# A change to a kernel

A Trainium2 kernel in Tile for eight cores. Each change is traced through the code before it is run; then its result is given, and at the end why.

## The reference

~~~python
import math
import jax, jax.numpy as jnp
from jax import lax
import numpy as np
D_MODEL = 2048
BATCH = 1
SEQ = 256
DEPTH = 1
CHUNK = 64
D_MIX = 2 * D_MODEL
SSD_WIDTH = D_MIX // 2
SBA_WIDTH = D_MIX - SSD_WIDTH
SSD_HEAD_DIM = 64
SSD_HEADS = SSD_WIDTH // SSD_HEAD_DIM
SSD_GROUPS = 4
SSD_STATE = 128
SSD_CONV = 4
SBA_HEAD_DIM = 128
SBA_HEADS = SBA_WIDTH // SBA_HEAD_DIM
Q_BLOCK = 128
EPS = 1e-6
CONV_DIM = SSD_WIDTH + 2 * SSD_GROUPS * SSD_STATE
IN_SPLITS = (
    SSD_WIDTH,
    SSD_WIDTH + CONV_DIM,
    SSD_WIDTH + CONV_DIM + SSD_HEADS,
    SSD_WIDTH + CONV_DIM + SSD_HEADS + SBA_WIDTH,
    SSD_WIDTH + CONV_DIM + SSD_HEADS + 2 * SBA_WIDTH,
    SSD_WIDTH + CONV_DIM + SSD_HEADS + 3 * SBA_WIDTH,
)
IN_COLS = SSD_WIDTH + CONV_DIM + SSD_HEADS + 4 * SBA_WIDTH
kernel_name = "hybrid_ssd_stickbreaking_parallel_heads"
def rmsnorm(x, w):
    xf = x.astype(jnp.float32)
    y = xf * lax.rsqrt(jnp.mean(xf * xf, axis=-1, keepdims=True) + EPS)
    return (y * w.astype(jnp.float32)).astype(x.dtype)
def causal_depthwise_conv(u, w, b):
    k_taps = w.shape[0]
    seq = u.shape[1]
    up = jnp.pad(u, ((0, 0), (k_taps - 1, 0), (0, 0)))
    out = b
    for j in range(k_taps):
        out = out + w[j] * up[:, j:j + seq]
    return out
def ssd_chunked_scan(x, dt, a_head, bm, cm):
    bsz, seq, n_heads, hd = x.shape
    g, n = bm.shape[2], bm.shape[3]
    r = n_heads // g
    nc = seq // CHUNK
    xs = (x.astype(jnp.float32) * dt[..., None]).reshape(bsz, nc, CHUNK, g, r, hd)
    da = (dt * a_head).reshape(bsz, nc, CHUNK, g, r).transpose(0, 3, 4, 1, 2)
    bc = bm.astype(jnp.float32).reshape(bsz, nc, CHUNK, g, n)
    cc = cm.astype(jnp.float32).reshape(bsz, nc, CHUNK, g, n)
    a_cum = jnp.cumsum(da, axis=-1)
    tri = jnp.tril(jnp.ones((CHUNK, CHUNK), dtype=bool))
    seg = a_cum[..., :, None] - a_cum[..., None, :]
    decay_in = jnp.exp(jnp.where(tri, seg, -jnp.inf))
    cb = jnp.einsum('bclgn,bcsgn->bgcls', cc, bc)
    y_diag = jnp.einsum('bgcls,bgrcls,bcsgrp->bclgrp', cb, decay_in, xs)
    decay_states = jnp.exp(a_cum[..., -1:] - a_cum)
    states = jnp.einsum('bclgn,bgrcl,bclgrp->cbgrpn', bc, decay_states, xs)
    chunk_decay = jnp.exp(a_cum[..., -1]).transpose(3, 0, 1, 2)
    def step(h, inp):
        s_c, d_c = inp
        return h * d_c[..., None, None] + s_c, h
    _, prev = lax.scan(step, jnp.zeros(states.shape[1:], jnp.float32), (states, chunk_decay))
    y_off = jnp.einsum('bclgn,cbgrpn,bgrcl->bclgrp', cc, prev, jnp.exp(a_cum))
    return (y_diag + y_off).reshape(bsz, seq, n_heads * hd)
def stick_breaking_attention(q, k, v):
    bsz, n_heads, seq, hd = q.shape
    n_blocks = seq // Q_BLOCK
    scale = 1.0 / math.sqrt(hd)
    kf = k.astype(jnp.float32)
    vf = v.astype(jnp.float32)
    key_pos = jnp.arange(seq)
    def block(i):
        start = i * Q_BLOCK
        qb = lax.dynamic_slice_in_dim(q, start, Q_BLOCK, axis=2).astype(jnp.float32)
        z = jnp.einsum('bhqd,bhkd->bhqk', qb, kf) * scale
        qpos = start + jnp.arange(Q_BLOCK)
        earlier = key_pos[None, :] < qpos[:, None]
        log_keep = jnp.where(earlier, jax.nn.log_sigmoid(-z), 0.0)
        later_sum = lax.cumsum(log_keep, axis=3, reverse=True) - log_keep
        weight = jnp.where(earlier, jnp.exp(jax.nn.log_sigmoid(z) + later_sum), 0.0)
        return jnp.einsum('bhqk,bhkd->bhqd', weight, vf)
    out = lax.map(block, jnp.arange(n_blocks))
    return out.transpose(1, 0, 3, 2, 4).reshape(bsz, seq, n_heads * hd)
def hybrid_layer(x, norm_w, w_in, conv_w, conv_b, dt_bias, a_log, d_skip, ssd_norm_w, w_out):
    bsz, seq, _ = x.shape
    h = rmsnorm(x, norm_w)
    proj = h @ w_in
    z, xbc, dt_raw, q, k, v, g = jnp.split(proj, IN_SPLITS, axis=-1)
    xbc = jax.nn.silu(causal_depthwise_conv(xbc, conv_w, conv_b))
    gn = SSD_GROUPS * SSD_STATE
    xs, bm, cm = jnp.split(xbc, (SSD_WIDTH, SSD_WIDTH + gn), axis=-1)
    xs = xs.reshape(bsz, seq, SSD_HEADS, SSD_HEAD_DIM)
    bm = bm.reshape(bsz, seq, SSD_GROUPS, SSD_STATE)
    cm = cm.reshape(bsz, seq, SSD_GROUPS, SSD_STATE)
    dt = jax.nn.softplus(dt_raw.astype(jnp.float32) + dt_bias.astype(jnp.float32))
    a_head = -jnp.exp(a_log.astype(jnp.float32))
    y = ssd_chunked_scan(xs, dt, a_head, bm, cm)
    y = y + (d_skip.astype(jnp.float32)[:, None] * xs.astype(jnp.float32)).reshape(bsz, seq, SSD_WIDTH)
    yg = (y * jax.nn.silu(z.astype(jnp.float32))).reshape(bsz, seq, SSD_GROUPS, SSD_WIDTH // SSD_GROUPS)
    yg = yg * lax.rsqrt(jnp.mean(yg * yg, axis=-1, keepdims=True) + EPS)
    y_ssd = yg.reshape(bsz, seq, SSD_WIDTH) * ssd_norm_w.astype(jnp.float32)
    def heads(t):
        return t.reshape(bsz, seq, SBA_HEADS, SBA_HEAD_DIM).transpose(0, 2, 1, 3)
    o = stick_breaking_attention(heads(q), heads(k), heads(v))
    y_sba = o * jax.nn.silu(g.astype(jnp.float32))
    mix = jnp.concatenate([y_ssd, y_sba], axis=-1).astype(x.dtype)
    return x + mix @ w_out
def setup_float32(seed: int = 0) -> dict:
    key = jax.random.key(0)
    ks = jax.random.split(key, 12)
    f32 = jnp.float32
    x = jax.random.normal(ks[0], (BATCH, SEQ, D_MODEL), f32)
    norm_w = 1.0 + 0.02 * jax.random.normal(ks[1], (DEPTH, D_MODEL), f32)
    w_in = jax.random.normal(ks[2], (DEPTH, D_MODEL, IN_COLS), f32) * D_MODEL ** -0.5
    conv_w = jax.random.normal(ks[3], (DEPTH, SSD_CONV, CONV_DIM), f32) * SSD_CONV ** -0.5
    conv_b = 0.02 * jax.random.normal(ks[4], (DEPTH, CONV_DIM), f32)
    dt0 = jnp.exp(jax.random.uniform(ks[5], (DEPTH, SSD_HEADS), f32,
                                     math.log(1e-3), math.log(1e-1)))
    dt_bias = dt0 + jnp.log(-jnp.expm1(-dt0))
    a_log = jnp.log(jax.random.uniform(ks[6], (DEPTH, SSD_HEADS), f32, 1.0, 16.0))
    d_skip = 1.0 + 0.02 * jax.random.normal(ks[7], (DEPTH, SSD_HEADS), f32)
    ssd_norm_w = 1.0 + 0.02 * jax.random.normal(ks[8], (DEPTH, SSD_WIDTH), f32)
    w_out = jax.random.normal(ks[9], (DEPTH, D_MIX, D_MODEL), f32) * D_MIX ** -0.5
    final_norm_w = 1.0 + 0.02 * jax.random.normal(ks[10], (D_MODEL,), f32)
    return {"x": x, "norm_w": norm_w, "w_in": w_in, "conv_w": conv_w, "conv_b": conv_b,
            "dt_bias": dt_bias, "a_log": a_log, "d_skip": d_skip, "ssd_norm_w": ssd_norm_w,
            "w_out": w_out, "final_norm_w": final_norm_w}
def reference_float32(x, norm_w, w_in, conv_w, conv_b, dt_bias, a_log, d_skip, ssd_norm_w, w_out, final_norm_w):
    h = x
    for i in range(DEPTH):
        h = hybrid_layer(h, norm_w[i], w_in[i], conv_w[i], conv_b[i], dt_bias[i], a_log[i],
                         d_skip[i], ssd_norm_w[i], w_out[i])
    return rmsnorm(h, final_norm_w)
_drawn_inputs = setup_float32
def setup_float32(seed=0):
    import zlib
    import numpy as np
    out = dict(_drawn_inputs(seed))
    spreads = {}
    factors = {'norm_w': 2.933,
     'conv_b': 10.174,
     'd_skip': 61.008,
     'ssd_norm_w': 21.825,
     'final_norm_w': 8.18}
    for name, (base, spread) in spreads.items():
        noise = np.random.default_rng([zlib.crc32(name.encode()), seed]).standard_normal(out[name].shape)
        drawn = base * np.exp(spread * noise) if base else spread * noise
        out[name] = __import__('jax').numpy.asarray(drawn.astype(out[name].dtype))
    for name, factor in factors.items():
        out[name] = (out[name] * factor).astype(out[name].dtype)
    return out
def setup_inputs():
    return {k: jnp.asarray(v).astype(jnp.bfloat16) for k, v in setup_float32(0).items()}
def reference(**inputs):
    out = reference_float32(**{k: v.astype(jnp.float32) for k, v in inputs.items()})
    return jax.tree.map(lambda v: v.astype(jnp.bfloat16), out)
~~~

## The kernel

This version passes the check below.

~~~python
import concourse.bass as bass
import concourse.tile as tile
from concourse import mybir
from contextlib import ExitStack
BF = mybir.dt.bfloat16
F32 = mybir.dt.float32
ACT = mybir.ActivationFunctionType
ALU = mybir.AluOpType
ENG = mybir.EngineType
ALL = [list(range(8))]
EPS = 1e-6
D = 2048
NEG = -1e30
O_Z, O_X, O_B, O_C, O_DT, O_Q, O_K, O_V, O_G = (
    0, 2048, 4096, 4608, 5120, 5152, 7200, 9248, 11296)
def input_shard_spec():
    return {}
def kernel(tc, ins, outs):
    nc = tc.nc
    x, w_in, w_out = ins["x"], ins["w_in"], ins["w_out"]
    out = outs[0]
    V, S, G, P = nc.vector, nc.scalar, nc.gpsimd, nc.tensor
    with ExitStack() as es:
        cst = es.enter_context(tc.tile_pool(name="cst", bufs=1))
        wp = es.enter_context(tc.tile_pool(name="wp", bufs=1))
        sb = es.enter_context(tc.tile_pool(name="sb", bufs=1))
        rot = es.enter_context(tc.tile_pool(name="rot", bufs=2))
        pmm = es.enter_context(tc.tile_pool(name="pmm", bufs=3, space=bass.MemoryType.PSUM))
        pat = es.enter_context(tc.tile_pool(name="pat", bufs=3, space=bass.MemoryType.PSUM))
        psm = es.enter_context(tc.tile_pool(name="psm", bufs=2, space=bass.MemoryType.PSUM))
        def MM(out, lhsT, rhs, start, stop):
            P.matmul(out=out, lhsT=lhsT, rhs=rhs, start=start, stop=stop, skip_group_check=True)
        ident = cst.tile([128, 128], BF, name="ident")
        G.memset(ident[:], 1.0)
        G.affine_select(out=ident[:], in_=ident[:], pattern=[[-1, 128]], compare_op=ALU.is_equal, fill=0.0, base=0, channel_multiplier=1)
        ones = cst.tile([128, 128], BF, name="ones")
        V.memset(ones[:], 1.0)
        epst = cst.tile([128, 1], F32, name="epst")
        V.memset(epst[:], EPS)
        S.preload_act_table_set("natural_log_exp_and_others")
        onef = cst.tile([128, 128], F32, name="onef")
        G.memset(onef[:], 1.0)
        half = cst.tile([1, 2, 128], BF, name="half")
        G.memset(half[:], 0.0)
        G.memset(half[:, 0, 0:64], 1.0)
        G.memset(half[:, 1, 64:128], 1.0)
        xt = [sb.tile([128, D], BF, name=f"x{i}") for i in range(2)]
        nwr = cst.tile([16, 128], BF, name="nwr")
        fwr = cst.tile([8, 256], BF, name="fwr")
        S.dma_start(out=nwr[:], in_=ins["norm_w"][0, :].rearrange("(k p) -> k p", p=128))
        for i in range(2):
            for c in range(2):
                nc.sync.dma_start(out=xt[i][:, 1024 * c:1024 * c + 1024], in_=x[0, i * 128:i * 128 + 128, 1024 * c:1024 * c + 1024])
        S.dma_start(out=fwr[:], in_=ins["final_norm_w"].rearrange("(j c) -> j c", j=8))
        pall = cst.tile([6, 3072], BF, name="pall")
        hall = cst.tile([1, 96], BF, name="hall")
        G.dma_start(out=hall[:, 0:32], in_=ins["dt_bias"][:, :])
        G.dma_start(out=hall[:, 32:64], in_=ins["a_log"][:, :])
        G.dma_start(out=hall[:, 64:96], in_=ins["d_skip"][:, :])
        G.dma_start(out=pall[0:4, :], in_=ins["conv_w"][0])
        G.dma_start(out=pall[4:5, :], in_=ins["conv_b"][:, :])
        G.dma_start(out=pall[5:6, 0:2048], in_=ins["ssd_norm_w"][:, :])
        pid = nc.partition_id()
        grp = pid // 2
        wr = w_in[0].rearrange("(k p) c -> p k c", p=128)
        def wload(name, base, n, width, pieces=1, t=None):
            t = wp.tile([128, 16, width], BF, name=name) if t is None else t
            q = 16 // pieces
            for p in range(pieces):
                nc.sync.dma_start(out=t[:, q * p:q * p + q, 0:width], in_=wr[:, q * p:q * p + q, bass.ds(n * width + base, width)])
            return t
        wx = wload("wx", O_X, pid, 256, 4)
        wvd = wp.tile([128, 16, 260], BF, name="wvd")
        nc.sync.dma_start(out=wvd[:, :, 256:260], in_=wr[:, :, bass.ds(pid * 4 + O_DT, 4)])
        wload("wv", O_V, pid, 256, 2, wvd)
        wb = wload("wb", O_B, grp, 128)
        wc = wload("wc", O_C, grp, 128)
        wq = wload("wq", O_Q, pid, 256)
        wk = wload("wk", O_K, pid, 256)
        wz = wload("wz", O_Z, pid, 256)
        wg = wload("wg", O_G, pid, 256)
        wo = wp.tile([128, 4, D], BF, name="wo")
        wor = w_out[0]
        nc.sync.dma_start(out=wo[:, 0:2, :], in_=wor[bass.ds(pid * 256, 256), :].rearrange("(k p) c -> p k c", p=128))
        nc.sync.dma_start(out=wo[:, 2:4, :], in_=wor[bass.ds(pid * 256 + 2048, 256), :].rearrange("(k p) c -> p k c", p=128))
        xres = []
        for i in range(2):
            t = cst.tile([128, 256], BF, name=f"xres{i}")
            nc.sync.dma_start(out=t[:], in_=x[0, bass.ds(pid * 16 + i * 128, 16), :].rearrange("t (j c) -> (t j) c", j=8))
            xres.append(t)
        hT = sb.tile([128, 16, 256], BF, name="hT")
        nw = cst.tile([128, 16], F32, name="nw")
        ss = sb.tile([128, 2, 2], F32, name="ss")
        rs = sb.tile([128, 2], F32, name="rs")
        junk = sb.tile([128, 1024], BF, name="junk")
        junk2 = sb.tile([128, 1024], BF, name="junk2")
        wm = pmm.tile([128, 512], F32, name="wm", tag="pmm")
        def spare(n):
            for _ in range(n):
                MM(wm[:, 0:128], ones[:], ones[:], True, True)
        v_sb = sb.tile([128, 2, 256], BF, name="v")
        dtr = sb.tile([128, 2, 4], F32, name="dtr")
        RB = sb.tile([128, 256], F32, name="RB")
        diag = sb.tile([128, 2, 128], F32, name="diag")
        hrow = cst.tile([1, 12], BF, name="hrow")
        prow = cst.tile([6, 512], BF, name="prow")
        pp = cst.tile([128, 4, 8], F32, name="pp")
        hpar = cst.tile([128, 16], F32, name="hpar")
        aexp = cst.tile([128, 4], F32, name="aexp")
        def proj(w, c0, ps):
            for k in range(16):
                MM(ps, w[:, k, c0:c0 + 128], hT[:, k, :], k == 0, k == 15)
        def ptile(name):
            return pmm.tile([128, 512], F32, name=name, tag="pmm")
        def square(i, kk, eng):
            src = xt[i][:, kk * 1024:kk * 1024 + 1024]
            if eng is S:
                S.activation(out=junk[:], in_=src, func=ACT.Square, accum_out=ss[:, i, kk:kk + 1])
            else:
                V.scalar_tensor_tensor(out=junk2[:], in0=src, scalar=1.0, in1=src, op0=ALU.mult, op1=ALU.mult, accum_out=ss[:, i, kk:kk + 1])
        def scaled(i, kk, tp, eng):
            if eng is S:
                for k in range(8):
                    S.activation(out=hT[:, kk * 8 + k, i * 128:(i + 1) * 128], in_=tp[:, k, :], func=ACT.Identity, scale=nw[:, kk * 8 + k:kk * 8 + k + 1])
            else:
                V.tensor_tensor(out=hT[:, kk * 8:kk * 8 + 8, i * 128:(i + 1) * 128], in0=tp[:], in1=nw[:, kk * 8:kk * 8 + 8].unsqueeze(2).to_broadcast([128, 8, 128]), op=ALU.mult)
        with tc.manual_schedule(engines={ENG.PE, ENG.Activation, ENG.DVE}):
            spare(24)
            pt = psm.tile([128, 64], BF, name="pt", tag="psm")
            P.transpose(out=pt[:, 0:16], in_=nwr[:], identity=ident[0:16, 0:16])
            V.tensor_copy(out=nw[:], in_=pt[:, 0:16])
            square(0, 0, S)
            square(0, 1, S)
            tps = {}
            for i in range(2):
                for kk in range(2):
                    pool, tag = (pmm, "pmm") if i == kk == 1 else (pat, "pat")
                    tp = pool.tile([128, 8, 128], BF, name="tp", tag=tag)
                    for k in range(8):
                        P.transpose(out=tp[:, k, :], in_=xt[i][:, (kk * 8 + k) * 128:(kk * 8 + k + 1) * 128], identity=ident[:])
                    spare((2, 2, 2, 6)[2 * i + kk])
                    tps[i, kk] = tp
            scaled(0, 1, tps[0, 1], S)
            scaled(0, 0, tps[0, 0], V)
            scaled(1, 0, tps[1, 0], V)
            scaled(1, 1, tps[1, 1], V)
            square(1, 0, S)
            square(1, 1, V)
            V.tensor_tensor(out=rs[:], in0=ss[:, :, 0], in1=ss[:, :, 1], op=ALU.add)
            S.activation(out=rs[:], in_=rs[:], func=ACT.Ln, scale=1.0 / D, bias=epst[:])
            S.activation(out=rs[:], in_=rs[:], func=ACT.Exp, scale=-0.5)
            px = []
            for n in range(2):
                ps = ptile("px")
                proj(wx, 128 * n, ps[:, 0:256])
                px.append(ps)
            for i in range(2):
                V.tensor_scalar(out=diag[:, i, :], in0=ident[:], scalar1=rs[:, i:i + 1], scalar2=None, op0=ALU.mult)
            rbp = psm.tile([128, 256], F32, name="rbp", tag="psm")
            MM(rbp[:], onef[:], diag[:].rearrange("p i t -> p (i t)"), True, True)
            S.copy(out=RB[:], in_=rbp[:])
            V.tensor_copy(out=hrow[:].rearrange("p (a h) -> p a h", a=3), in_=hall[:].rearrange("p (a h) -> p a h", a=3)[:, :, bass.ds(pid * 4, 4)])
            V.tensor_copy(out=prow[:, 0:256], in_=pall[:, bass.ds(pid * 256, 256)])
            V.tensor_copy(out=prow[0:5, 256:512].rearrange("j (b c) -> j b c", b=2), in_=pall[0:5, 2048:3072].rearrange("j (b c) -> j b c", b=2)[:, :, bass.ds(grp * 128, 128)])
            pt2 = psm.tile([128, 4, 8], BF, name="pt2", tag="psm")
            for n in range(4):
                r = 6 if n < 2 else 5
                P.transpose(out=pt2[:, n, 0:r], in_=prow[0:r, 128 * n:128 * n + 128], identity=ident[0:r, 0:r])
            V.tensor_copy(out=pp[:, :, 0:5], in_=pt2[:, :, 0:5])
            V.tensor_copy(out=pp[:, 0:2, 5:6], in_=pt2[:, 0:2, 5:6])
            hp = psm.tile([128, 16], F32, name="hp", tag="psm")
            dsk = hrow[:, 8:12].rearrange("p (j h) -> p h j", h=2)
            MM(hp[:, 0:12], ones[0:1, :], hrow[:], True, False)
            MM(hp[:, 12:14], half[:, 0, :], dsk[:, 0, :], False, False)
            MM(hp[:, 12:14], half[:, 1, :], dsk[:, 1, :], False, True)
            V.tensor_copy(out=hpar[:, 0:14], in_=hp[:, 0:14])
            S.activation(out=aexp[:], in_=hpar[:, 4:8], func=ACT.Exp)
            for i in range(2):
                pv = ptile("pv")
                for k in range(16):
                    MM(pv[:, 0:260], hT[:, k, i * 128:(i + 1) * 128], wvd[:, k, :], k == 0, k == 15)
                S.activation(out=v_sb[:, i, :], in_=pv[:, 0:256], func=ACT.Identity, scale=rs[:, i:i + 1])
                V.scalar_tensor_tensor(out=dtr[:, i, :], in0=pv[:, 256:260], scalar=rs[:, i:i + 1], in1=hpar[:, 0:4], op0=ALU.mult, op1=ALU.add)
        none = cst.tile([128, 128], BF, name="none")
        G.memset(none[:], -1.0)
        U = cst.tile([128, 256], BF, name="U")
        G.memset(U[:], 1.0)
        G.affine_select(out=U[:], in_=U[:], pattern=[[1, 256]], compare_op=ALU.is_ge, fill=0.0, base=0, channel_multiplier=-1)
        Un = cst.tile([128, 128], BF, name="Un")
        G.memset(Un[:], -1.0)
        G.affine_select(out=Un[:], in_=Un[:], pattern=[[1, 128]], compare_op=ALU.is_ge, fill=0.0, base=0, channel_multiplier=-1)
        daw = sb.tile([128, 2, 2, 96], BF, name="daw")
        G.memset(daw[:], 0.0)
        selh = cst.tile([96, 4, 128], BF, name="selh")
        G.memset(selh[:], 0.0)
        for c in range(3):
            G.affine_select(out=selh[:], in_=selh[:], pattern=[[-1, 4], [0, 128]], compare_op=ALU.not_equal, fill=1.0, base=-32 * c, channel_multiplier=1)
        mssd = cst.tile([128, 128], BF, name="mssd")
        G.memset(mssd[:], 0.0)
        G.affine_select(out=mssd[:], in_=mssd[:], pattern=[[1, 128]], compare_op=ALU.is_ge, fill=NEG, base=0, channel_multiplier=-1)
        xp = sb.tile([128, 2, 2, 2, 128], BF, name="xp")
        G.memset(xp[:], 0.0)
        msba = cst.tile([128, 128], BF, name="msba")
        G.memset(msba[:], 0.0)
        G.affine_select(out=msba[:], in_=msba[:], pattern=[[1, 128]], compare_op=ALU.is_gt, fill=NEG, base=0, channel_multiplier=-1)
        Lneg = cst.tile([128, 128], BF, name="Lneg")
        G.memset(Lneg[:], -1.0)
        G.affine_select(out=Lneg[:], in_=Lneg[:], pattern=[[-1, 128]], compare_op=ALU.is_ge, fill=0.0, base=0, channel_multiplier=1)
        sel = cst.tile([128, 8, 16, 8], BF, name="sel")
        G.memset(sel[:], 0.0)
        s16 = cst.tile([128, 16], BF, name="s16")
        G.memset(s16[:], 0.0)
        for r in range(8):
            G.affine_select(out=s16[:], in_=s16[:], pattern=[[-1, 16]], compare_op=ALU.not_equal, fill=1.0, base=-16 * r, channel_multiplier=1)
        for j in range(8):
            G.tensor_copy(out=sel[:, j, :, j], in_=s16[:])
        gsum = cst.tile([128, 16, 8], F32, name="gsum")
        G.memset(gsum[:], 1.0)
        G.affine_select(out=gsum[:], in_=gsum[:], pattern=[[-8, 16], [0, 8]], compare_op=ALU.is_ge, fill=0.0, base=0, channel_multiplier=1)
        G.affine_select(out=gsum[:], in_=gsum[:], pattern=[[8, 16], [0, 8]], compare_op=ALU.is_ge, fill=0.0, base=7, channel_multiplier=-1)
        self8 = cst.tile([8, 16, 8], BF, name="self8")
        G.memset(self8[:], 1.0)
        G.affine_select(out=self8[:], in_=self8[:], pattern=[[0, 16], [-1, 8]], compare_op=ALU.is_equal, fill=0.0, base=0, channel_multiplier=1)
        pm8 = cst.tile([8, 8], F32, name="pm8")
        G.memset(pm8[:], 1.0)
        G.affine_select(out=pm8[:], in_=pm8[:], pattern=[[-2, 4], [0, 2]], compare_op=ALU.is_ge, fill=0.0, base=0, channel_multiplier=1)
        G.affine_select(out=pm8[:], in_=pm8[:], pattern=[[2, 4], [0, 2]], compare_op=ALU.is_ge, fill=0.0, base=1, channel_multiplier=-1)
        pmask = cst.tile([8, 128], F32, name="pmask")
        G.tensor_copy(out=pmask[:], in_=pm8[:, bass.ds(pid, 1)].to_broadcast([8, 128]))
        sqall = sb.tile([8, 256], F32, name="sqall")
        part = [sb.tile([128, D], BF, name=f"part{i}") for i in range(2)]
        recv = [sb.tile([128, D], BF, name=f"recv{i}") for i in range(2)]
        fin = [sb.tile([128, 8, 256], BF, name=f"fin{i}") for i in range(2)]
        cc = es.enter_context(tc.collective(replica_groups=ALL, shared_outs=[sqall[:], recv[0][:], recv[1][:], fin[0][:], fin[1][:]], sems=7))
        def sigmoid(dst, src):
            V.tensor_scalar(out=dst, in0=src, scalar1=-40.0, scalar2=None, op0=ALU.max)
            S.activation(out=dst, in_=dst, func=ACT.Exp, scale=-1.0)
            S.activation(out=dst, in_=dst, func=ACT.Ln, bias=1.0)
            S.activation(out=dst, in_=dst, func=ACT.Exp, scale=-1.0)
        class Proj:
            def __init__(self, name, w, c0):
                self.ps, self.w, self.c0, self.k = ptile(name), w, c0, 0
            def go(self, n=16):
                for k in range(self.k, min(16, self.k + n)):
                    MM(self.ps[:, 0:256], self.w[:, k, self.c0:self.c0 + 128], hT[:, k, :], k == 0, k == 15)
                self.k += n
                return self.ps
        xbc = sb.tile([128, 4, 256], BF, name="xbc")
        def conv(ps, n):
            ux = rot.tile([128, 256], F32, name="ux")
            V.tensor_tensor(out=ux[:], in0=ps[:, 0:256], in1=RB[:], op=ALU.mult)
            acc = rot.tile([128, 256], F32, name="acc")
            S.activation(out=acc[:], in_=ux[:], func=ACT.Identity, scale=pp[:, n, 3:4], bias=pp[:, n, 4:5])
            for j in (2, 1, 0):
                sh = 3 - j
                V.scalar_tensor_tensor(out=acc[:, sh:256], in0=ux[:, 0:256 - sh], scalar=pp[:, n, j:j + 1], in1=acc[:, sh:256], op0=ALU.mult, op1=ALU.add)
            sx = rot.tile([128, 256], F32, name="sx")
            sigmoid(sx[:], acc[:])
            V.tensor_tensor(out=xbc[:, n, :], in0=acc[:], in1=sx[:], op=ALU.mult)
        dt_ = sb.tile([128, 2, 4], F32, name="dt_")
        def time_steps():
            dab = sb.tile([128, 2, 4], F32, name="dab")
            S.activation(out=dab[:], in_=dtr[:], func=ACT.Abs)
            S.activation(out=dab[:], in_=dab[:], func=ACT.Exp, scale=-1.0)
            S.activation(out=dab[:], in_=dab[:], func=ACT.Ln, bias=1.0)
            V.scalar_tensor_tensor(out=dt_[:], in0=dtr[:], scalar=0.0, in1=dab[:], op0=ALU.max, op1=ALU.add)
            da = sb.tile([128, 2, 4], F32, name="da")
            V.scalar_tensor_tensor(out=da[:], in0=dt_[:], scalar=-1.0, in1=aexp[:].unsqueeze(1).to_broadcast([128, 2, 4]), op0=ALU.mult, op1=ALU.mult)
            for c in range(3):
                V.tensor_copy(out=daw[:, 0, :, 32 * c:32 * c + 4], in_=da[:])
            dlo = sb.tile([128, 2, 4], F32, name="dlo")
            V.tensor_tensor(out=dlo[:], in0=da[:], in1=daw[:, 0, :, 0:4], op=ALU.subtract)
            for c in range(3):
                V.tensor_copy(out=daw[:, 1, :, 32 * c:32 * c + 4], in_=dlo[:])
        cut = sb.tile([96, 256], BF, name="cut")
        ncum = sb.tile([128, 8], F32, name="ncum")
        def running_sums():
            cup = psm.tile([96, 256], F32, name="cup", tag="psm")
            ncp = psm.tile([128, 8], F32, name="ncp", tag="psm")
            for u in range(2):
                MM(cup[:], daw[:, u, 0, :], U[:], u == 0, False)
                MM(cup[:, 128:256], daw[:, u, 1, :], U[:, 0:128], False, u == 1)
            for u in range(2):
                MM(ncp[:, 0:4], Un[:], daw[:, u, 0, 0:4], u == 0, False)
                MM(ncp[:, 4:8], Un[:], daw[:, u, 1, 0:4], False, False)
                MM(ncp[:, 4:8], none[:], daw[:, u, 0, 0:4], False, u == 1)
            cur = sb.tile([96, 256], F32, name="cur")
            S.copy(out=cut[:], in_=cup[:])
            V.tensor_tensor(out=cur[:], in0=cup[:], in1=cut[:], op=ALU.subtract)
            S.copy(out=cut[32:64, :], in_=cur[32:64, :])
            S.copy(out=cut[64:96, :], in_=cur[64:96, :])
            V.tensor_tensor(out=cut[64:96, :], in0=cur[64:96, :], in1=cut[64:96, :], op=ALU.subtract)
            V.tensor_copy(out=ncum[:], in_=ncp[:])
        def x_token_major():
            for b in range(2):
                tp = psm.tile([128, 2, 128], BF, name="xtp", tag="psm")
                for n in range(2):
                    P.transpose(out=tp[:, n, :], in_=xbc[:, n, b * 128:(b + 1) * 128], identity=ident[:])
                for h in range(4):
                    pr, hh = h // 2, h % 2
                    V.tensor_scalar(out=xp[:, b, pr, hh, 64 * hh:64 * hh + 64], in0=tp[:, pr, 64 * hh:64 * hh + 64], scalar1=dt_[:, b, h:h + 1], scalar2=None, op0=ALU.mult)
        decs = []
        def decay(h):
            sg = pat.tile([128, 384], F32, name="sg", tag="pat")
            MM(sg[:, 0:256], selh[:, h, :], cut[:], True, False)
            MM(sg[:, 256:384], selh[:, h, :], cut[:, 128:256], False, False)
            MM(sg[:, 0:128], ident[:], mssd[:], False, False)
            MM(sg[:, 256:384], ident[:], mssd[:], False, True)
            dec = sb.tile([128, 384], BF, name=f"dec{h}")
            S.activation(out=dec[:, 0:256], in_=sg[:, 0:256], func=ACT.Exp, bias=ncum[:, h:h + 1])
            S.activation(out=dec[:, 256:384], in_=sg[:, 256:384], func=ACT.Exp, bias=ncum[:, 4 + h:5 + h])
            decs.append(dec)
        cbm = sb.tile([128, 384], BF, name="cbm")
        ms = []
        def c_times_b():
            cbp = psm.tile([128, 384], F32, name="cbp", tag="psm")
            MM(cbp[:, 0:256], xbc[:, 2, 0:128], xbc[:, 3, :], True, False)
            MM(cbp[:, 256:384], xbc[:, 2, 128:256], xbc[:, 3, 128:256], False, True)
            S.copy(out=cbm[:], in_=cbp[:])
            for h in range(4):
                dec = decs[h]
                m = sb.tile([128, 384], BF, name=f"m{h}")
                V.tensor_tensor(out=m[:], in0=dec[:], in1=cbm[:], op=ALU.mult)
                ms.append(m)
        yps, yts = [], []
        def ssd_out(h):
            pr, hh = h // 2, h % 2
            if hh == 0:
                yps.append(pat.tile([128, 256], F32, name="yp", tag="pat"))
            yp, m = yps[pr], ms[h]
            MM(yp[:], xp[:, 0, pr, hh, :], m[:, 0:256], hh == 0, False)
            MM(yp[:, 128:256], xp[:, 1, pr, hh, :], m[:, 256:384], False, hh == 1)
            if hh == 1:
                yt = sb.tile([128, 256], F32, name=f"yt{pr}")
                V.scalar_tensor_tensor(out=yt[:], in0=xbc[:, pr, :], scalar=hpar[:, 12 + pr:13 + pr], in1=yp[:], op0=ALU.mult, op1=ALU.add)
                yts.append(yt)
        qk = sb.tile([128, 2, 2, 256], BF, name="qk")
        def to_qk(ps, s_, n):
            V.scalar_tensor_tensor(out=qk[:, s_, n, :], in0=ps[:, 0:256], scalar=(128.0 ** -0.5 if s_ == 0 else 1.0), in1=RB[:], op0=ALU.mult, op1=ALU.mult)
        zs, sphs, osb = [], [], []
        def scores(h):
            z = pat.tile([128, 384], F32, name="z", tag="pat")
            MM(z[:, 0:256], qk[:, 1, h, 0:128], qk[:, 0, h, :], True, False)
            MM(z[:, 256:384], qk[:, 1, h, 128:256], qk[:, 0, h, 128:256], False, False)
            MM(z[:, 0:128], ident[:], msba[:], False, False)
            MM(z[:, 256:384], ident[:], msba[:], False, False)
            zs.append(z)
            a = rot.tile([128, 384], F32, name="a")
            S.activation(out=a[:], in_=z[:], func=ACT.Abs)
            S.activation(out=a[:], in_=a[:], func=ACT.Exp, scale=-1.0)
            S.activation(out=a[:], in_=a[:], func=ACT.Ln, bias=1.0)
            sp = rot.tile([128, 384], F32, name="sp")
            V.scalar_tensor_tensor(out=sp[:], in0=z[:], scalar=0.0, in1=a[:], op0=ALU.max, op1=ALU.add)
            sph = rot.tile([128, 2, 384], BF, name="sph")
            V.tensor_copy(out=sph[:, 0], in_=sp[:])
            V.tensor_tensor(out=sph[:, 1], in0=sp[:], in1=sph[:, 0], op=ALU.subtract)
            sphs.append(sph)
        wts = []
        def later_sums(h):
            z, sph = zs[h], sphs[h]
            for u in range(2):
                MM(z[:, 0:256], Lneg[:], sph[:, u, 0:256], False, False)
                MM(z[:, 128:256], none[:], sph[:, u, 256:384], False, False)
                MM(z[:, 256:384], Lneg[:], sph[:, u, 256:384], False, u == 1)
            wt = rot.tile([128, 384], BF, name="wt")
            S.activation(out=wt[:], in_=z[:], func=ACT.Exp)
            wts.append(wt)
        def attend(h):
            o = psm.tile([128, 256], F32, name="o", tag="psm")
            MM(o[:], v_sb[:, 0, 128 * h:128 * h + 128], wts[h][:, 0:256], True, False)
            MM(o[:, 128:256], v_sb[:, 1, 128 * h:128 * h + 128], wts[h][:, 256:384], False, True)
            ob = sb.tile([128, 256], F32, name=f"osb{h}")
            V.tensor_copy(out=ob[:], in_=o[:])
            osb.append(ob)
        yg = sb.tile([128, 2, 256], F32, name="yg")
        ysq = sb.tile([128, 2, 256], BF, name="ysq")
        mix = sb.tile([128, 4, 256], BF, name="mix")
        def zgate(ps, pr):
            zt = rot.tile([128, 256], F32, name="zt")
            V.tensor_tensor(out=zt[:], in0=ps[:, 0:256], in1=RB[:], op=ALU.mult)
            zg = rot.tile([128, 256], F32, name="zg")
            sigmoid(zg[:], zt[:])
            yz = rot.tile([128, 256], F32, name="yz")
            V.tensor_tensor(out=yz[:], in0=yts[pr][:], in1=zt[:], op=ALU.mult)
            V.tensor_tensor(out=yg[:, pr, :], in0=yz[:], in1=zg[:], op=ALU.mult)
            V.tensor_tensor(out=ysq[:, pr, :], in0=yg[:, pr, :], in1=yg[:, pr, :], op=ALU.mult)
        def square_sums():
            sqp = psm.tile([1, 256], F32, name="sqp", tag="psm")
            for pr in range(2):
                MM(sqp[:], ones[:, 0:1], ysq[:, pr, :], pr == 0, pr == 1)
            sqr = sb.tile([1, 256], F32, name="sqr")
            V.tensor_copy(out=sqr[:], in_=sqp[:])
            cc.remote_dma_broadcast_einops(sqall[:], sqr[:], remote_sem=cc.sems[0], repeat="R p f -> S (R p) f")
            cc.wait_inc(cc.sems[0], 16, acquire=[sqall[:]])
        def group_norm():
            sgp = psm.tile([128, 256], F32, name="sgp", tag="psm")
            MM(sgp[:], pmask[:], sqall[:], True, True)
            rb = sb.tile([128, 256], F32, name="rb")
            S.activation(out=rb[:], in_=sgp[:], func=ACT.Ln, scale=1.0 / 512, bias=epst[:])
            S.activation(out=rb[:], in_=rb[:], func=ACT.Exp, scale=-0.5)
            for pr in range(2):
                V.scalar_tensor_tensor(out=mix[:, pr, :], in0=yg[:, pr, :], scalar=pp[:, pr, 5:6], in1=rb[:], op0=ALU.mult, op1=ALU.mult)
        def ggate(ps, n):
            gt = rot.tile([128, 256], F32, name="gt")
            V.tensor_tensor(out=gt[:], in0=ps[:, 0:256], in1=RB[:], op=ALU.mult)
            gs = rot.tile([128, 256], F32, name="gs")
            sigmoid(gs[:], gt[:])
            og = rot.tile([128, 256], F32, name="og")
            V.tensor_tensor(out=og[:], in0=osb[n][:], in1=gt[:], op=ALU.mult)
            V.tensor_tensor(out=mix[:, 2 + n, :], in0=og[:], in1=gs[:], op=ALU.mult)
        es.enter_context(tc.manual_schedule(engines={ENG.PE}))
        for n in range(2):
            conv(px[n], n)
        time_steps()
        b_ = Proj("pb", wb, 0)
        conv(b_.go(), 2)
        c_ = Proj("pc", wc, 0)
        c_.go(8)
        running_sums()
        conv(c_.go(8), 3)
        q0 = Proj("pq", wq, 0)
        q0.go(8)
        x_token_major()
        to_qk(q0.go(8), 0, 0)
        decay(0)
        q1 = Proj("pq", wq, 128)
        q1.go(4)
        decay(1)
        q1.go(4)
        decay(2)
        to_qk(q1.go(8), 0, 1)
        decay(3)
        c_times_b()
        z0 = Proj("pz", wz, 0)
        z0.go(8)
        ssd_out(0)
        z0.go(4)
        ssd_out(1)
        z0.go(4)
        ssd_out(2)
        zgate(z0.ps, 0)
        z1 = Proj("pz", wz, 128)
        z1.go(4)
        ssd_out(3)
        zgate(z1.go(12), 1)
        k0 = Proj("pk", wk, 0)
        to_qk(k0.go(16), 1, 0)
        k1 = Proj("pk", wk, 128)
        k1.go(8)
        scores(0)
        to_qk(k1.go(8), 1, 1)
        square_sums()
        g0 = Proj("pg", wg, 0)
        g0.go(6)
        scores(1)
        g0.go(6)
        group_norm()
        later_sums(0)
        g0.go(4)
        g1 = Proj("pg", wg, 128)
        g1.go(4)
        later_sums(1)
        attend(0)
        ggate(g0.ps, 0)
        fwp = psm.tile([128, 256], F32, name="fwp", tag="psm")
        MM(fwp[:], self8[:].rearrange("p t j -> p (t j)"), fwr[:], True, True)
        fw = cst.tile([128, 256], F32, name="fw")
        S.copy(out=fw[:], in_=fwp[:])
        g1.go(6)
        attend(1)
        g1.go(6)
        ggate(g1.ps, 1)
        def outproj(po, i, j, ks):
            for k in ks:
                MM(po[:], mix[:, k, i * 128:(i + 1) * 128], wo[:, k, j * 512:(j + 1) * 512], k == 0, k == 3)
        def send(po, i, j):
            if j % 2 == 0:
                V.tensor_copy(out=part[i][:, j * 512:(j + 1) * 512], in_=po[:])
            else:
                S.copy(out=part[i][:, j * 512:(j + 1) * 512], in_=po[:])
                c = slice(512 * (j - 1), 512 * (j + 1))
                sem = cc.sems[1 + 2 * i + j // 2]
                cc.remote_dma_broadcast_einops(recv[i][:, c], part[i][:, c], remote_sem=sem, rearrange="R (S p) c -> S (R p) c")
                cc.wait_inc(sem, 16, acquire=[recv[i][:, c]])
        def reduce(i):
            rd = psm.tile([128, 256], F32, name="rd", tag="psm")
            for j in range(8):
                MM(rd[:], sel[:, j].rearrange("p t j -> p (t j)"), recv[i][:, j * 256:(j + 1) * 256], j == 0, j == 7)
            hs = sb.tile([128, 256], F32, name=f"hs{i}")
            V.tensor_tensor(out=hs[:], in0=rd[:], in1=xres[i][:], op=ALU.add)
            hq = sb.tile([128, 256], BF, name=f"hq{i}")
            fs = sb.tile([128, 4], F32, name=f"fs{i}")
            S.activation(out=hq[:], in_=hs[:], func=ACT.Square, accum_out=fs[:, 0:1])
            return hs, fs
        def finish(i, hs, fs):
            st = psm.tile([128, 1], F32, name="st", tag="psm")
            MM(st[:], gsum[:].rearrange("p t j -> p (t j)"), fs[:, 0:1], True, True)
            S.activation(out=fs[:, 1:2], in_=st[:], func=ACT.Ln, scale=1.0 / D, bias=epst[:])
            S.activation(out=fs[:, 2:3], in_=fs[:, 1:2], func=ACT.Exp, scale=-0.5)
            fo = sb.tile([128, 256], BF, name=f"fo{i}")
            V.scalar_tensor_tensor(out=fo[:], in0=hs[:], scalar=fs[:, 2:3], in1=fw[:], op0=ALU.mult, op1=ALU.mult)
            cc.remote_dma_broadcast_einops(fin[i][:], fo[:], remote_sem=cc.sems[5 + i], repeat="R p c -> S p R c")
            cc.wait_inc(cc.sems[5 + i], 16, acquire=[fin[i][:]])
            nc.sync.dma_start(out=out[0, i * 128:(i + 1) * 128, :].rearrange("(r t) (j c) -> (t j) r c", t=16, j=8), in_=fin[i][:])
        def otile(j):
            return ptile("po") if j % 2 == 0 else pat.tile([128, 512], F32, name="po", tag="pat")
        early = []
        for j in range(4):
            po = otile(j)
            outproj(po, 0, j, (0, 1, 2))
            early.append(po)
        for j in range(4):
            outproj(early[j], 0, j, (3,))
            send(early[j], 0, j)
        for j in range(4):
            if j == 3:
                first = reduce(0)
            po = otile(j)
            outproj(po, 1, j, range(4))
            send(po, 1, j)
        finish(0, *first)
        spare(20)
        last = reduce(1)
        finish(1, *last)
~~~

## The check

Each version is built for the chip and then run in the instruction-level simulator with its race detector on. The run must end, and the outputs must be finite and agree with the reference within bounds. A version can fail by a data race, a semaphore race, a deadlock, NaN or inf, wrong values, a read of memory that it has not written, or a refusal by the build. The simulator fills memory that was never written with NaN and refuses most reads of bytes that still belong to an earlier tile. Tile gives a tile its slot at its first write; tiles of one tag take their slots in the order in which the code first writes them, while other ready work may be reordered; a deadlock over slots is found when the kernel is built.

## Change 1, to the kernel above

~~~diff
--- before.py
+++ after.py
@@ -79,15 +79,10 @@
         wk = wload("wk", O_K, pid, 256)
         wz = wload("wz", O_Z, pid, 256)
         wg = wload("wg", O_G, pid, 256)
-        wo = wp.tile([128, 4, D], BF, name="wo")
-        wor = w_out[0]
-        nc.sync.dma_start(out=wo[:, 0:2, :], in_=wor[bass.ds(pid * 256, 256), :].rearrange("(k p) c -> p k c", p=128))
-        nc.sync.dma_start(out=wo[:, 2:4, :], in_=wor[bass.ds(pid * 256 + 2048, 256), :].rearrange("(k p) c -> p k c", p=128))
-        xres = []
-        for i in range(2):
-            t = cst.tile([128, 256], BF, name=f"xres{i}")
-            nc.sync.dma_start(out=t[:], in_=x[0, bass.ds(pid * 16 + i * 128, 16), :].rearrange("t (j c) -> (t j) c", j=8))
-            xres.append(t)
+        wo = wp.tile([128, 32, 256], BF, name="wo")
+        wor = w_out[0].rearrange("(k p) c -> p k c", p=128)
+        for c in range(2):
+            nc.sync.dma_start(out=wo[:, 16 * c:16 * c + 16, :], in_=wor[:, 16 * c:16 * c + 16, bass.ds(pid * 256, 256)])
         hT = sb.tile([128, 16, 256], BF, name="hT")
         nw = cst.tile([128, 16], F32, name="nw")
         ss = sb.tile([128, 2, 2], F32, name="ss")
@@ -206,21 +201,13 @@
         Lneg = cst.tile([128, 128], BF, name="Lneg")
         G.memset(Lneg[:], -1.0)
         G.affine_select(out=Lneg[:], in_=Lneg[:], pattern=[[-1, 128]], compare_op=ALU.is_ge, fill=0.0, base=0, channel_multiplier=1)
-        sel = cst.tile([128, 8, 16, 8], BF, name="sel")
-        G.memset(sel[:], 0.0)
-        s16 = cst.tile([128, 16], BF, name="s16")
-        G.memset(s16[:], 0.0)
-        for r in range(8):
-            G.affine_select(out=s16[:], in_=s16[:], pattern=[[-1, 16]], compare_op=ALU.not_equal, fill=1.0, base=-16 * r, channel_multiplier=1)
-        for j in range(8):
-            G.tensor_copy(out=sel[:, j, :, j], in_=s16[:])
-        gsum = cst.tile([128, 16, 8], F32, name="gsum")
-        G.memset(gsum[:], 1.0)
-        G.affine_select(out=gsum[:], in_=gsum[:], pattern=[[-8, 16], [0, 8]], compare_op=ALU.is_ge, fill=0.0, base=0, channel_multiplier=1)
-        G.affine_select(out=gsum[:], in_=gsum[:], pattern=[[8, 16], [0, 8]], compare_op=ALU.is_ge, fill=0.0, base=7, channel_multiplier=-1)
-        self8 = cst.tile([8, 16, 8], BF, name="self8")
-        G.memset(self8[:], 1.0)
-        G.affine_select(out=self8[:], in_=self8[:], pattern=[[0, 16], [-1, 8]], compare_op=ALU.is_equal, fill=0.0, base=0, channel_multiplier=1)
+        own8 = cst.tile([8, 128], BF, name="own8")
+        G.tensor_copy(out=own8[:], in_=ident[0:8, bass.ds(pid, 1)].to_broadcast([8, 128]))
+        xres = []
+        for i in range(2):
+            t = cst.tile([128, 256], BF, name=f"xres{i}")
+            G.tensor_copy(out=t[:], in_=xt[i][:, bass.ds(pid * 256, 256)])
+            xres.append(t)
         pm8 = cst.tile([8, 8], F32, name="pm8")
         G.memset(pm8[:], 1.0)
         G.affine_select(out=pm8[:], in_=pm8[:], pattern=[[-2, 4], [0, 2]], compare_op=ALU.is_ge, fill=0.0, base=0, channel_multiplier=1)
@@ -228,13 +215,15 @@
         pmask = cst.tile([8, 128], F32, name="pmask")
         G.tensor_copy(out=pmask[:], in_=pm8[:, bass.ds(pid, 1)].to_broadcast([8, 128]))
         sqall = sb.tile([8, 256], F32, name="sqall")
-        part = [sb.tile([128, D], BF, name=f"part{i}") for i in range(2)]
-        recv = [sb.tile([128, D], BF, name=f"recv{i}") for i in range(2)]
-        fin = [sb.tile([128, 8, 256], BF, name=f"fin{i}") for i in range(2)]
-        cc = es.enter_context(tc.collective(replica_groups=ALL, shared_outs=[sqall[:], recv[0][:], recv[1][:], fin[0][:], fin[1][:]], sems=7))
+        mall = [sb.tile([128, 8, 256], BF, name=f"mall{i}") for i in range(4)]
+        fin = [sb.tile([128, 8, 258], BF, name=f"fin{i}") for i in range(2)]
+        cc = es.enter_context(tc.collective(replica_groups=ALL, shared_outs=[sqall[:], *(t[:] for t in mall), fin[0][:], fin[1][:]], sems=7))
+        def gather(dst, src, sem):
+            cc.remote_dma_broadcast_einops(dst[:], src, remote_sem=cc.sems[sem], repeat="R p f -> S p R f")
+            cc.wait_inc(cc.sems[sem], 16, acquire=[dst[:]])
         def sigmoid(dst, src):
-            V.tensor_scalar(out=dst, in0=src, scalar1=-40.0, scalar2=None, op0=ALU.max)
-            S.activation(out=dst, in_=dst, func=ACT.Exp, scale=-1.0)
+            V.tensor_scalar(out=src, in0=src, scalar1=-40.0, scalar2=None, op0=ALU.max)
+            S.activation(out=dst, in_=src, func=ACT.Exp, scale=-1.0)
             S.activation(out=dst, in_=dst, func=ACT.Ln, bias=1.0)
             S.activation(out=dst, in_=dst, func=ACT.Exp, scale=-1.0)
         class Proj:
@@ -400,6 +389,7 @@
             S.activation(out=rb[:], in_=rb[:], func=ACT.Exp, scale=-0.5)
             for pr in range(2):
                 V.scalar_tensor_tensor(out=mix[:, pr, :], in0=yg[:, pr, :], scalar=pp[:, pr, 5:6], in1=rb[:], op0=ALU.mult, op1=ALU.mult)
+                gather(mall[pr], mix[:, pr, :], 1 + pr)
         def ggate(ps, n):
             gt = rot.tile([128, 256], F32, name="gt")
             V.tensor_tensor(out=gt[:], in0=ps[:, 0:256], in1=RB[:], op=ALU.mult)
@@ -408,6 +398,7 @@
             og = rot.tile([128, 256], F32, name="og")
             V.tensor_tensor(out=og[:], in0=osb[n][:], in1=gt[:], op=ALU.mult)
             V.tensor_tensor(out=mix[:, 2 + n, :], in0=og[:], in1=gs[:], op=ALU.mult)
+            gather(mall[2 + n], mix[:, 2 + n, :], 3 + n)
         es.enter_context(tc.manual_schedule(engines={ENG.PE}))
         for n in range(2):
             conv(px[n], n)
@@ -463,62 +454,39 @@
         attend(0)
         ggate(g0.ps, 0)
         fwp = psm.tile([128, 256], F32, name="fwp", tag="psm")
-        MM(fwp[:], self8[:].rearrange("p t j -> p (t j)"), fwr[:], True, True)
+        MM(fwp[:], own8[:], fwr[:], True, True)
         fw = cst.tile([128, 256], F32, name="fw")
         S.copy(out=fw[:], in_=fwp[:])
         g1.go(6)
         attend(1)
         g1.go(6)
         ggate(g1.ps, 1)
-        def outproj(po, i, j, ks):
-            for k in ks:
-                MM(po[:], mix[:, k, i * 128:(i + 1) * 128], wo[:, k, j * 512:(j + 1) * 512], k == 0, k == 3)
-        def send(po, i, j):
-            if j % 2 == 0:
-                V.tensor_copy(out=part[i][:, j * 512:(j + 1) * 512], in_=po[:])
-            else:
-                S.copy(out=part[i][:, j * 512:(j + 1) * 512], in_=po[:])
-                c = slice(512 * (j - 1), 512 * (j + 1))
-                sem = cc.sems[1 + 2 * i + j // 2]
-                cc.remote_dma_broadcast_einops(recv[i][:, c], part[i][:, c], remote_sem=sem, rearrange="R (S p) c -> S (R p) c")
-                cc.wait_inc(sem, 16, acquire=[recv[i][:, c]])
-        def reduce(i):
-            rd = psm.tile([128, 256], F32, name="rd", tag="psm")
-            for j in range(8):
-                MM(rd[:], sel[:, j].rearrange("p t j -> p (t j)"), recv[i][:, j * 256:(j + 1) * 256], j == 0, j == 7)
-            hs = sb.tile([128, 256], F32, name=f"hs{i}")
-            V.tensor_tensor(out=hs[:], in0=rd[:], in1=xres[i][:], op=ALU.add)
-            hq = sb.tile([128, 256], BF, name=f"hq{i}")
-            fs = sb.tile([128, 4], F32, name=f"fs{i}")
-            S.activation(out=hq[:], in_=hs[:], func=ACT.Square, accum_out=fs[:, 0:1])
-            return hs, fs
-        def finish(i, hs, fs):
-            st = psm.tile([128, 1], F32, name="st", tag="psm")
-            MM(st[:], gsum[:].rearrange("p t j -> p (t j)"), fs[:, 0:1], True, True)
-            S.activation(out=fs[:, 1:2], in_=st[:], func=ACT.Ln, scale=1.0 / D, bias=epst[:])
-            S.activation(out=fs[:, 2:3], in_=fs[:, 1:2], func=ACT.Exp, scale=-0.5)
-            fo = sb.tile([128, 256], BF, name=f"fo{i}")
-            V.scalar_tensor_tensor(out=fo[:], in0=hs[:], scalar=fs[:, 2:3], in1=fw[:], op0=ALU.mult, op1=ALU.mult)
-            cc.remote_dma_broadcast_einops(fin[i][:], fo[:], remote_sem=cc.sems[5 + i], repeat="R p c -> S p R c")
-            cc.wait_inc(cc.sems[5 + i], 16, acquire=[fin[i][:]])
-            nc.sync.dma_start(out=out[0, i * 128:(i + 1) * 128, :].rearrange("(r t) (j c) -> (t j) r c", t=16, j=8), in_=fin[i][:])
-        def otile(j):
-            return ptile("po") if j % 2 == 0 else pat.tile([128, 512], F32, name="po", tag="pat")
-        early = []
-        for j in range(4):
-            po = otile(j)
-            outproj(po, 0, j, (0, 1, 2))
-            early.append(po)
-        for j in range(4):
-            outproj(early[j], 0, j, (3,))
-            send(early[j], 0, j)
-        for j in range(4):
-            if j == 3:
-                first = reduce(0)
-            po = otile(j)
-            outproj(po, 1, j, range(4))
-            send(po, 1, j)
-        finish(0, *first)
-        spare(20)
-        last = reduce(1)
-        finish(1, *last)
+        po = [ptile("po") for _ in range(2)]
+        def outproj(i, n):
+            for r in range(8):
+                k = 2 * r + n if n < 2 else 14 + 2 * r + n
+                MM(po[i][:, 0:256], mall[n][:, r, i * 128:(i + 1) * 128], wo[:, k, :], False, n == 3 and r == 7)
+        def finish(i):
+            fo = sb.tile([128, 129], F32, name=f"fo{i}")
+            fb = fo[:].bitcast(BF)
+            hq = rot.tile([128, 256], BF, name="hq")
+            S.activation(out=hq[:], in_=po[i][:, 0:256], func=ACT.Square, accum_out=fo[:, 128:129])
+            V.tensor_tensor(out=fb[:, 0:256], in0=po[i][:, 0:256], in1=fw[:], op=ALU.mult)
+            gather(fin[i], fb, 5 + i)
+            tot = sb.tile([128, 1], F32, name=f"tot{i}")
+            V.tensor_reduce(out=tot[:], in_=fin[i][:].bitcast(F32)[:, :, 128], axis=mybir.AxisListType.X, op=ALU.add)
+            S.activation(out=tot[:], in_=tot[:], func=ACT.Ln, scale=1.0 / D, bias=epst[:])
+            S.activation(out=tot[:], in_=tot[:], func=ACT.Exp, scale=-0.5)
+            ob = sb.tile([128, 8, 256], BF, name=f"ob{i}")
+            V.tensor_scalar(out=ob[:, 0:5], in0=fin[i][:, 0:5, 0:256], scalar1=tot[:], scalar2=None, op0=ALU.mult)
+            S.activation(out=ob[:, 5:8], in_=fin[i][:, 5:8, 0:256], func=ACT.Identity, scale=tot[:])
+            nc.sync.dma_start(out=out[0, i * 128:(i + 1) * 128, :], in_=ob[:].rearrange("p r c -> p (r c)"))
+        for i in range(2):
+            MM(po[i][:, 0:256], ident[:], xres[i][:], True, False)
+            outproj(i, 0)
+        for i in range(2):
+            outproj(i, 1)
+        for i in range(2):
+            outproj(i, 2)
+            outproj(i, 3)
+            finish(i)
~~~

### Trace

1. The diff, hunk by hunk.
 - Weights: `wo` goes from [128, 4, 2048] to [128, 32, 256], loaded as a column slice by two DMAs. The DRAM loads of `xres` go.
 - Constants: `sel`, `s16`, `gsum` and `self8` go. `own8` [8, 128] arrives, and `xres` becomes GpSimd copies out of `xt`.
 - Collective: `part` and `recv` go. `mall0..3` [128, 8, 256] arrive, `fin` grows to 258 columns, and `gather` is new. There are still 7 semaphores.
 - `sigmoid` clamps `src` in place.
 - `group_norm` and `ggate` each end in gathers, on semaphores 1 to 4.
 - `fwp` uses `own8`.
 - The tail: two `po` tiles (tag pmm), `outproj` over `mall`, and a `finish` that carries an fp32 sum inside a bf16 row. The late `spare(20)` goes.

2. Does `wo` match `mall`? `wo[p, k, c]` is w_out row 128k+p, column 256·pid+c. Core r holds SSD channels 256r+128n+p in `mix[:, n]`, which is block 2r+n: r=0, n=0 gives 0; r=3, n=1 gives 7; r=7, n=1 gives 15. The SBA half starts at row 2048, which is block 16. For n=2, `14 + 2 * r + n` gives 16 at r=0 and 30 at r=7; for n=3 it gives 17 and 31. All 32 blocks occur once. The lhsT is [128 channels, 128 tokens] and the rhs is [128 channels, 256], so the output is [tokens, 256 own columns].

3. Is the accumulation opened properly? `MM(po[i][:, 0:256], ident[:], xres[i][:], True, False)` opens each `po`, and the other 32 matmuls pass start=False. The two `po` tiles are in different slots, so the clear for one, which the Trainium skill's PSUM page bounds to one bank, does not touch the other. The stop falls on n=3, r=7, which `outproj(i, 3)` issues last. The identity adds x exactly in bf16. This closes.

4. Does the tag pmm still move? Three slots exist. `wm` is now last written by `spare` in the first block, so it holds a slot for less time than before. At the tail, `g0.ps` is read by `ggate(g0.ps, 0)` and `g1.ps` by `ggate(g1.ps, 1)`, both before `po`. Neither read needs a later PE instruction, so two slots come free.

5. `own8`: `ident[0:8, bass.ds(pid, 1)].to_broadcast([8, 128])` is 1 only on row pid. Then `fwp[t, c] = fwr[pid, c]`, which is final_norm_w[256·pid+c], matching the `po` columns. The `xres` slice ends at 7·256+256=2048, inside `xt`. `ident` and `xt` are written under those names before the reads, and both copies are SBUF to SBUF, legal on GpSimd. The `own8` copy reads partitions 0-7, all of one Q7 core.

6. `sigmoid` changes `acc`, `zt` and `gt`, which are multiplied afterwards. Does the clamp alter values? Below -40 the product is about -40·e^-40, about 1.7e-16, against a true value that is smaller still. All three sources are fp32 SBUF tiles, never PSUM. The later reads, such as `in0=acc[:], in1=sx[:]`, use the same tile and are tracked.

7. Semaphores: `sqall` uses 0, the `mall` gathers use `1 + pr` (1, 2) and `3 + n` (3, 4), and `fin` uses `5 + i` (5, 6). Each takes one broadcast and one wait of 16, so no wait can be met by another transfer's increments. Every core sends a piece before it waits on that piece, in the same order, so no circle arises: sem 1's wait needs only the eight sem 1 sends. The sources `mix[:, n, :]` and `fo` are not rewritten. The `mall` tiles have no earlier reader, and `acquire=[dst[:]]` precedes the PE reads.

8. PE order at the tail: outproj 0 and 1 for both i, then 2, 3 and `finish(0)`, then 2 and 3 for i=1. `finish` holds no PE work, so PE waits only on gathers whose producers are earlier PE groups.

9. The packed row: `fo` is [128, 129] fp32, 516 bytes, and `fb` is 258 bf16. ACT writes the sum to `fo[:, 128:129]`, bytes 512-515; DVE writes `fb[:, 0:256]`, bytes 0-511. They are disjoint and together cover the row, so `gather(fin[i], fb, 5 + i)` reads no unwritten byte. ACT and DVE both read `po[i]`'s bank; Tile orders those. A `fin` row of 258 bf16 is again 516 bytes, a multiple of 4, so `.bitcast(F32)[:, :, 128]` picks the eight sums at word stride 129.

10. Can the transport as bf16 raise a non-finite value? The low half of an fp32 sum, seen as bf16, may have exponent bits all ones, about one case in 256. The compute instructions avoid it: the scalings read `fin[i][:, 0:5, 0:256]` and `[:, 5:8, 0:256]`, and the reduce reads the word as fp32. Only the copying DMA names those halves as bf16, with the same dtype on both sides, so no cast changes bits. Whether the simulator inspects copied bf16 data for NaN is not printed; this stays a risk rather than a finding.

11. Values: `tot` sums eight parts of 256 columns, 2048 in all, hence `scale=1.0 / D`. Then Ln and Exp(-0.5) give the reciprocal root. `po·fw` is rounded to bf16, scaled by `tot`, and rounded again: two bf16 roundings. `ob[:, r, c]` is column 256r+c, matching "p r c -> p (r c)".

12. Space, in bytes per partition.
 - wp: 8192+8320+8192+32768+16384=73856.
 - rot: nine 1024 tiles, `a` and `sp` 1536 each, `sph` 1536, `wt` 768 and `hq` 512 make 15104, twice 30208.
 - sb: large tiles `xt` 8192, `hT` 8192, `junk` pair 4096, `mall` 16384, `fin` 8256, `ob` 8192, about 53300. The remainder (`xp`, `xbc`, `dec`, `m`, `yt`, `qk`, `osb`, `yg`, `mix` and smaller) is about 34000.
 - cst: about 16000, with `pall` 6144.
 
 The sum is about 207400, against about 208 KiB. The change adds 8192 (`ob`), 1024 (`hq` rotation), 256 (`own8`) and small padding. It removes 2048 (`hs`), 1024 (old `hq`), 2048 (`sel`) and about 800 more. `mall` replaces `part` and `recv` byte for byte.

13. The margin in step 12 is near 5 KiB, so the sb remainder is added exactly: v 1024, RB 1024, diag 1024, daw 768, xp 2048, xbc 2048, cut 512, cur 1024, dec 3072, cbm 768, m 3072, yt 2048, qk 2048, osb 2048, yg 2048, ysq 1024, mix 2048, sqall 1024, sqr 1024, rb 1024, fo 1088 = 31808, plus about 400 of small tiles. The sum of step 12 falls to about 205600, so about 7 KiB remain.

14. Weighing: indices, slots, semaphores and coverage all close. The riskiest new access is the fp32 sum read out of `fin`; the full write of `fo` and `acquire=[dst[:]]` close it. What remains open is a finiteness test on the bf16 view of that sum in the DMA. The forecast is a pass, with E as the likeliest alternative.

Verdict before the run: it passes the check (chance of passing: 70 in 100).

### Result

The version produced NaN or inf.

~~~text
concourse.bass_interp.WorkerFailure: Worker process crashed during simulation: 3 (exit code 1), 4 (exit code 1), 7 (exit code 1), 8 (exit code 1)
Worker 3 raised bass_rust.NonfiniteError: fo0_958 has 1 nan elements, 0.0030281007751937986%
(The other workers' errors are in this exception's `raised`, and on stderr.)
~~~

## Trying a fix

Step 10 already found this, left open. One NaN among fo0's 128·258 = 33024 bf16 elements is 0.003028%, the message's figure. It is likely a half of `fo[:, 128:129]`, sent through `fb`. The repair sends fp32 words: each packed pair's finite odd bf16 supplies their exponent.

~~~diff
--- before.py
+++ after.py
@@ -217,5 +217,5 @@
         sqall = sb.tile([8, 256], F32, name="sqall")
         mall = [sb.tile([128, 8, 256], BF, name=f"mall{i}") for i in range(4)]
-        fin = [sb.tile([128, 8, 258], BF, name=f"fin{i}") for i in range(2)]
+        fin = [sb.tile([128, 8, 129], F32, name=f"fin{i}") for i in range(2)]
         cc = es.enter_context(tc.collective(replica_groups=ALL, shared_outs=[sqall[:], *(t[:] for t in mall), fin[0][:], fin[1][:]], sems=7))
         def gather(dst, src, sem):
@@ -473,12 +473,13 @@
             S.activation(out=hq[:], in_=po[i][:, 0:256], func=ACT.Square, accum_out=fo[:, 128:129])
             V.tensor_tensor(out=fb[:, 0:256], in0=po[i][:, 0:256], in1=fw[:], op=ALU.mult)
-            gather(fin[i], fb, 5 + i)
+            gather(fin[i], fo[:], 5 + i)
+            fv = fin[i][:].bitcast(BF)
             tot = sb.tile([128, 1], F32, name=f"tot{i}")
-            V.tensor_reduce(out=tot[:], in_=fin[i][:].bitcast(F32)[:, :, 128], axis=mybir.AxisListType.X, op=ALU.add)
+            V.tensor_reduce(out=tot[:], in_=fin[i][:, :, 128], axis=mybir.AxisListType.X, op=ALU.add)
             S.activation(out=tot[:], in_=tot[:], func=ACT.Ln, scale=1.0 / D, bias=epst[:])
             S.activation(out=tot[:], in_=tot[:], func=ACT.Exp, scale=-0.5)
             ob = sb.tile([128, 8, 256], BF, name=f"ob{i}")
-            V.tensor_scalar(out=ob[:, 0:5], in0=fin[i][:, 0:5, 0:256], scalar1=tot[:], scalar2=None, op0=ALU.mult)
-            S.activation(out=ob[:, 5:8], in_=fin[i][:, 5:8, 0:256], func=ACT.Identity, scale=tot[:])
+            V.tensor_scalar(out=ob[:, 0:5], in0=fv[:, 0:5, 0:256], scalar1=tot[:], scalar2=None, op0=ALU.mult)
+            S.activation(out=ob[:, 5:8], in_=fv[:, 5:8, 0:256], func=ACT.Identity, scale=tot[:])
             nc.sync.dma_start(out=out[0, i * 128:(i + 1) * 128, :], in_=ob[:].rearrange("p r c -> p (r c)"))
         for i in range(2):
~~~

The broadcast now names 129 fp32 words: 128 pairs of finite bf16 values, whose upper half holds the exponent, and one finite sum. None can read as NaN or inf. Each row keeps its 516 bytes, so space and counts stand. The new risk is the narrowing `bitcast(BF)` of the three-dimensional `fin`; a value or race fault past the old stop is the other. Both look small. Chance of passing: 88 in 100.

The patched version passed the check.

The run confirms that the fp32 view and the three-dimensional `bitcast(BF)` pass, with no second fault behind them; it was not run on a chip. The patch quiets the check: `gather(fin[i], fo[:], 5 + i)` sends the same bytes as before, and the sums and scalings read the same bits. It adds no order and gives up no part of the change. The code shows no other packed row to mend.

## Why change 1 failed

The simulator judges a buffer's bytes as numbers of the view's dtype, a DMA source included. The rule comes from the refusal of `fo0` under the bf16 view and the pass of the same bytes as fp32. Before the change nothing was packed: `fo` held bf16 values only, and the square sums stayed in the F32 tile `fs`, which `MM(st[:], ...)` read as fp32.

Only the simulator's check objects. The gather has one dtype on both sides, so no cast occurs, and the sum is read back through `bitcast(F32)`, so a chip should give right values for change 1 as it stood (not run).

The trace in hindsight. Step 10 reached the exact place and gave it away: "this stays a risk rather than a finding". It had the odds, "about one case in 256", but did not multiply them by the 2048 sums of 128 rows, 8 cores and both `i`. That gives about eight expected hits, so one is nearly certain if such views are inspected. It treated inspection as unknown, although the check lists "NaN or inf" among the failures without limiting it to the outputs. "Only the copying DMA names those halves as bf16" was therefore the deciding fact, not a mitigation.

Step 14 then closed the riskiest access by coverage ("the full write of `fo`"), which answers an unwritten read, not finiteness under the view's dtype. It did name the finiteness test as open, yet forecast a pass without weighing it by the number of sums. The layout in step 9 and the normalisation in step 11 are right, and the patched version keeps both. Step 12's first space total, about 207400 bytes, was a little high; a recount gives about 205200, close to step 13's 205600 and inside the limit of about 208 KiB.

To carry over. When an fp32 value is packed into a bf16 row, check the dtype of every view that covers its bytes, the DMA's included, and multiply the chance of an all-ones exponent by the number of values carried. Carrying the row as fp32 is safe when its bf16 pairs are finite.
